# Vector engine start-up ordering against the first item's row gathers in the expert loop

A Trainium2 kernel in raw Bass, reviewed for correctness before it was run.

## The reference

~~~python
import math
import jax, jax.numpy as jnp
from jax import lax
import numpy as np
D_MODEL = 1024
BATCH = 1
SEQ = 1024
DEPTH = 1
CHUNK = 64
POOL_WIDTH = D_MODEL // 2
POOL_WINDOWS = (2, 4, 8, 16)
N_POOL_GROUPS = len(POOL_WINDOWS)
POOL_GROUP = POOL_WIDTH // N_POOL_GROUPS
ATTN_WIDTH = D_MODEL - POOL_WIDTH
HEAD_DIM = 64
N_HEADS = ATTN_WIDTH // HEAD_DIM
Q_BLOCK = 128
IN_WIDTH = POOL_WIDTH + 3 * ATTN_WIDTH + N_HEADS
N_EXPERTS = 32
TOP_K = 4
D_EXPERT = D_MODEL
SWIGLU_LIMIT = 7.0
SWIGLU_ALPHA = 1.702
EXPERT_BLOCK = 128
RMS_EPS = 1e-5
kernel_name = 'hybrid_pool_fox_moe_block'
def rms_norm(x, g):
    xf = x.astype(jnp.float32)
    y = xf * lax.rsqrt(jnp.mean(xf * xf, axis=-1, keepdims=True) + RMS_EPS)
    return (y * g.astype(jnp.float32)).astype(x.dtype)
def pool_mixer(u, w_pool, pool_scale):
    B, S, _ = u.shape
    uf = u.astype(jnp.float32)
    cs = jnp.cumsum(uf, axis=1)
    t = jnp.arange(S)
    outs = []
    for gi, w in enumerate(POOL_WINDOWS):
        sl = slice(gi * POOL_GROUP, (gi + 1) * POOL_GROUP)
        c = cs[:, :, sl]
        lower = jnp.pad(c[:, :S - w], ((0, 0), (w, 0), (0, 0)))
        cnt = jnp.minimum(t + 1, w).astype(jnp.float32)
        outs.append((c - lower) / cnt[None, :, None] - uf[:, :, sl])
    p = jnp.stack(outs, axis=2).astype(u.dtype)
    y = jnp.einsum('bsgc,gcd->bsgd', p, w_pool).reshape(B, S, POOL_WIDTH)
    return y * pool_scale
def forgetting_attention(q, k, v, log_f):
    B, H, S, Dh = q.shape
    c = jnp.cumsum(log_f, axis=-1)
    kf = k.astype(jnp.float32)
    key_pos = jnp.arange(S)
    scale = HEAD_DIM ** -0.5
    def block(i):
        start = i * Q_BLOCK
        qb = lax.dynamic_slice_in_dim(q, start, Q_BLOCK, axis=2).astype(jnp.float32)
        cb = lax.dynamic_slice_in_dim(c, start, Q_BLOCK, axis=2)
        logits = jnp.einsum('bhqd,bhkd->bhqk', qb, kf) * scale + cb[..., :, None] - c[..., None, :]
        q_pos = start + jnp.arange(Q_BLOCK)
        mask = key_pos[None, :] <= q_pos[:, None]
        logits = jnp.where(mask, logits, -jnp.inf)
        p = jax.nn.softmax(logits, axis=-1)
        return jnp.einsum('bhqk,bhkd->bhqd', p.astype(v.dtype), v)
    out = lax.map(block, jnp.arange(S // Q_BLOCK))
    return jnp.moveaxis(out, 0, 2).reshape(B, H, S, Dh)
def clamped_swiglu(a):
    x_glu, x_lin = a[..., :D_EXPERT], a[..., D_EXPERT:]
    x_glu = jnp.minimum(x_glu, SWIGLU_LIMIT)
    x_lin = jnp.clip(x_lin, -SWIGLU_LIMIT, SWIGLU_LIMIT)
    return x_glu * jax.nn.sigmoid(SWIGLU_ALPHA * x_glu) * (x_lin + 1.0)
def moe_ffn(h, w_router, b_router, w_up, b_up, w_down, b_down):
    B, S, D = h.shape
    T = B * S
    hf = h.reshape(T, D)
    logits = (hf @ w_router).astype(jnp.float32) + b_router.astype(jnp.float32)
    top_vals, top_idx = lax.top_k(logits, TOP_K)
    gates = jax.nn.softmax(top_vals, axis=-1)
    n_assign = T * TOP_K
    flat_e = top_idx.reshape(-1).astype(jnp.int32)
    flat_tok = jnp.arange(n_assign, dtype=jnp.int32) // TOP_K
    order = jnp.argsort(flat_e)
    sorted_e = flat_e[order]
    sorted_tok = flat_tok[order]
    sorted_gate = gates.reshape(-1)[order]
    counts = jnp.bincount(flat_e, length=N_EXPERTS)
    starts = jnp.cumsum(counts) - counts
    padded = (counts + EXPERT_BLOCK - 1) // EXPERT_BLOCK * EXPERT_BLOCK
    pad_ends = jnp.cumsum(padded)
    pad_starts = pad_ends - padded
    dest = pad_starts[sorted_e] + (jnp.arange(n_assign, dtype=jnp.int32) - starts[sorted_e])
    n_rows = n_assign + N_EXPERTS * EXPERT_BLOCK
    n_blocks = n_rows // EXPERT_BLOCK
    row_tok = jnp.full((n_rows,), T, jnp.int32).at[dest].set(sorted_tok)
    row_gate = jnp.zeros((n_rows,), jnp.float32).at[dest].set(sorted_gate)
    block_e = jnp.minimum(
        jnp.searchsorted(pad_ends, jnp.arange(n_blocks) * EXPERT_BLOCK, side='right'),
        N_EXPERTS - 1)
    h_pad = jnp.concatenate([hf, jnp.zeros((1, D), hf.dtype)], axis=0)
    xs = h_pad[row_tok].reshape(n_blocks, EXPERT_BLOCK, D)
    def expert_block(args):
        xb, e = args
        a = xb @ w_up[e] + b_up[e]
        return clamped_swiglu(a) @ w_down[e] + b_down[e]
    ys = lax.map(expert_block, (xs, block_e)).reshape(n_rows, D)
    contrib = ys.astype(jnp.float32) * row_gate[:, None]
    out = jax.ops.segment_sum(contrib, row_tok, num_segments=T + 1)[:T]
    return out.reshape(B, S, D).astype(h.dtype)
def setup_inputs(seed: int = 0) -> dict:
    key = jax.random.key(seed)
    ks = jax.random.split(key, 16)
    f32 = jnp.float32
    L = DEPTH
    def nrm(k, shape, scale):
        return jax.random.normal(k, shape, f32) * scale
    return {
        'x': nrm(ks[0], (BATCH, SEQ, D_MODEL), 1.0),
        'g_mix': 1.0 + nrm(ks[1], (L, D_MODEL), 0.05),
        'w_in': nrm(ks[2], (L, D_MODEL, IN_WIDTH), D_MODEL ** -0.5),
        'b_forget': 2.0 + nrm(ks[3], (L, N_HEADS), 0.5),
        'w_pool': nrm(ks[4], (L, N_POOL_GROUPS, POOL_GROUP, POOL_GROUP), POOL_GROUP ** -0.5),
        'pool_scale': 1.0 + nrm(ks[5], (L, POOL_WIDTH), 0.1),
        'w_out': nrm(ks[6], (L, D_MODEL, D_MODEL), D_MODEL ** -0.5),
        'g_ffn': 1.0 + nrm(ks[7], (L, D_MODEL), 0.05),
        'w_router': nrm(ks[8], (L, D_MODEL, N_EXPERTS), D_MODEL ** -0.5),
        'b_router': nrm(ks[9], (L, N_EXPERTS), 0.01),
        'w_up': nrm(ks[10], (L, N_EXPERTS, D_MODEL, 2 * D_EXPERT), D_MODEL ** -0.5),
        'b_up': nrm(ks[11], (L, N_EXPERTS, 2 * D_EXPERT), 0.01),
        'w_down': nrm(ks[12], (L, N_EXPERTS, D_EXPERT, D_MODEL), D_EXPERT ** -0.5),
        'b_down': nrm(ks[13], (L, N_EXPERTS, D_MODEL), 0.01),
        'g_final': 1.0 + nrm(ks[14], (D_MODEL,), 0.05),
    }
def reference(x, g_mix, w_in, b_forget, w_pool, pool_scale, w_out, g_ffn,
              w_router, b_router, w_up, b_up, w_down, b_down, g_final):
    B, S, D = x.shape
    for l in range(DEPTH):
        h = rms_norm(x, g_mix[l])
        proj = h @ w_in[l]
        o = POOL_WIDTH
        u = proj[..., :o]
        q = proj[..., o:o + ATTN_WIDTH]
        k = proj[..., o + ATTN_WIDTH:o + 2 * ATTN_WIDTH]
        v = proj[..., o + 2 * ATTN_WIDTH:o + 3 * ATTN_WIDTH]
        f_logit = proj[..., o + 3 * ATTN_WIDTH:]
        to_heads = lambda t: t.reshape(B, S, N_HEADS, HEAD_DIM).transpose(0, 2, 1, 3)
        log_f = jax.nn.log_sigmoid(f_logit.astype(jnp.float32) + b_forget[l].astype(jnp.float32))
        log_f = log_f.transpose(0, 2, 1)
        y_pool = pool_mixer(u, w_pool[l], pool_scale[l])
        y_attn = forgetting_attention(to_heads(q), to_heads(k), to_heads(v), log_f)
        y_attn = y_attn.transpose(0, 2, 1, 3).reshape(B, S, ATTN_WIDTH)
        x = x + jnp.concatenate([y_pool, y_attn], axis=-1) @ w_out[l]
        h2 = rms_norm(x, g_ffn[l])
        x = x + moe_ffn(h2, w_router[l], b_router[l], w_up[l], b_up[l], w_down[l], b_down[l])
    return rms_norm(x, g_final)
_drawn_inputs = setup_inputs
def setup_inputs(seed=0):
    import zlib
    import numpy as np
    out = dict(_drawn_inputs(seed))
    spreads = {}
    factors = {'b_up': 8.0, 'b_down': 8.0}
    for name, (base, spread) in spreads.items():
        noise = np.random.default_rng([zlib.crc32(name.encode()), seed]).standard_normal(out[name].shape)
        drawn = base * np.exp(spread * noise) if base else spread * noise
        out[name] = __import__('jax').numpy.asarray(drawn.astype(out[name].dtype))
    for name, factor in factors.items():
        out[name] = (out[name] * factor).astype(out[name].dtype)
    return out
~~~

## The kernel before

This version failed with a data race:

~~~text
RaceCondition: Single-core race (core 0)
WRITE(row_index_next_2912) without proper synchronization with prior op READ(row_index_next_2912) that updates rows1_landed to 16, but this WRITE only waited on rows1_landed >= 0.
Prior Instruction I-3172 :  PL DMACopy out=[dt.float32@xg_rows1_2906_set:[[1056, 32], [1, 1056]]] in=[dt.float32@h2g_d_set:[[1056, 1024], [1, 1056]], dt.uint32@row_index_next_2912_set+1:[[2, 32], [1, 1]], R[Pool_last_row]] queue=qPoolDynamic mode=Copy oob_is_err=False cce_op=AluOpType.bypass single_packet=False ant_dge_precooked=False  update:S[rows1_landed]+=16
Current Instruction I-4503 : DVE TensorTensor wait:S[index_sum_done]>=R[DVE_tmp_4429] out=[dt.uint32@row_index_next_2912_set:[[2, 128], [1, 2]]] in=[dt.float32@row_index_sum_2911_set:[[2, 128], [1, 2]], dt.float32@ps_set+2049:[[4096, 128], [2, 2]]] op=AluOpType.add  update:S[index_done]++1
~~~

Parts that the change does not touch are left out, as marked.

~~~python
from contextlib import ExitStack, nullcontext
import numpy as np
import concourse.bass as bass
from concourse import mybir
F32 = mybir.dt.float32
F32R = mybir.dt.float32r
BF16 = mybir.dt.bfloat16
I32 = mybir.dt.int32
U32 = mybir.dt.uint32
ALU = mybir.AluOpType
ACT = mybir.ActivationFunctionType
AX = mybir.AxisListType
P = 128
D = 1024
S = 1024
KT = D // P
NT = S // P
PW = 512
NG = 4
PAD = 16
AW = 512
HD = 64
NH = AW // HD
NE = 32
TOPK = 4
EPS = 1e-5
LIMIT = 7.0
ALPHA = 1.702
NEG = -1.0e30
CW = 512
NCH = 6
SLOTS = 160
MAX_ITEMS = 57 + 3
ITEMS = 64
WIDTHS = (128, 136, 152, SLOTS)
NCLS = len(WIDTHS)
NFULL = 7
NOBODY = 8192.0
ROW = D + NE
# ... lines 40 to 52 left out
def build(nc, x, g_mix, w_in, b_forget, w_pool, pool_scale, w_out, g_ffn, w_router, b_router,
          w_up, b_up, w_down, b_down, g_final, ident_in, out):
    ctx = ExitStack()
    with ctx:
        def sem(name):
            return ctx.enter_context(nc.semaphore(name))
        x_rows = x.rearrange("b s d -> (b s) d")
        out_rows = out.rearrange("b s d -> (b s) d")
        qk_d = nc.dram_tensor("qk_d", [2, 2, AW, S], F32).ap()
        v_d = nc.dram_tensor("v_d", [S, AW], F32).ap()
        negc_d = nc.dram_tensor("negc_d", [NH, 2, S], F32).ap()
        yp_d = nc.dram_tensor("yp_d", [PW, S], F32).ap()
        h2g_d = nc.dram_tensor("h2g_d", [S, ROW], F32).ap()
        acc_d = nc.dram_tensor("acc_d", [S, D], F32).ap()
# ... lines 67 to 81 left out
        ps = ctx.enter_context(nc.psum_tensor("ps", [P, 8 * 512], F32))
# ... lines 83 to 96 left out
        QS = [m.take(f"q_stack{i}", [P, S], F32R) for i in range(2)]
        KS = [m.take(f"k_stack{i}", [P, S], F32R) for i in range(2)]
# ... lines 99 to 124 left out
        QK_ROWS = HD + 2
        QA = [m.take(f"q_and_ones{i}", [P, S], F32R, at=u_at + 4 * S * i) for i in range(2)]
        KA = [m.take(f"k_rest_and_neg_c{i}", [P, S], F32R, at=u_at + 4 * S * (2 + i)) for i in range(2)]
        VH = [m.take(f"v_head{i}", [P, NT, HD], F32, at=pout_at + 4 * NT * HD * i) for i in range(2)]
# ... lines 129 to 138 left out
        N_V, N_U, N_Q, GRP = 0, NT, NT + 8, NT + 24
# ... lines 140 to 157 left out
        W_SLOT, REST_SLOT = (0, 1, 2, 1), (None, 3, 0, 3)
# ... lines 159 to 178 left out
        POOL_DONE = []
# ... lines 180 to 567 left out
        QT = 2 * NT
        ORDER = (7, 0, 6, 1, 5, 2, 4, 3)
        TB = 3 * NT
        OUTER, INNER = 0, 1
# ... lines 572 to 582 left out
        P_AHEAD = (2, 1)
# ... lines 584 to 814 left out
        BIGI = 4096
        DISP_CONSTS = 8 + NFULL + len(WIDTHS)
# ... lines 817 to 857 left out
        RV = 6
# ... lines 859 to 886 left out
        N_CLS, N_ROW = 6, 21
# ... lines 888 to 921 left out
        BLK = (P, SLOTS - P)
# ... lines 923 to 928 left out
        s_ix = sem("index_done")
        s_rw = [sem(f"rows{b}_landed") for b in range(2)]
        s_xt = sem("x_transposed")
        s_xe = [sem("xg_even_done"), sem("xg_odd_done")]
# ... lines 933 to 959 left out
        GLU = (0, 2)
        with nc.Block() as block:
# ... lines 962 to 985 left out
            def _(sp):
# ... lines 987 to 1000 left out
                for c in range(NCH):
                    if c == 1:
                        n_items = sp.value_load(nit[0:1, NCLS - 1:NCLS], min_val=NE, max_val=MAX_ITEMS)
                        sp.wait_ge(s_rw[0], 16)
                    sp.dma_start(raw[c][:], item_chunk(e0, c)).then_inc(s_raw[c], 16)
                with sp.Fori(0, n_items - 1) as i:
# ... lines 1007 to 1018 left out
            def _(pool):
# ... lines 1020 to 1060 left out
                def gather(i):
                    pool.wait_ge(s_ix, i + 1)
                    pool.reg_add(last_row, rows_less_2, 1)
                    for b in range(2):
                        pool.indirect_dma_start(out=rows[b][0:BLK[b], :], out_offset=None, in_=h2g_d,
                                                in_offset=bass.IndirectOffsetOnAxis(ap=ixn[0:BLK[b], b:b + 1], axis=0),
                                                bounds_check=last_row, oob_is_err=False).then_inc(s_rw[b], 16)
                pool.sem_inc(s_sd, 1)
                pool.wait_ge(s_z, 3)
# ... lines 1070 to 1073 left out
                n_items = pool.value_load(nit[0:1, NCLS - 1:NCLS], min_val=NE, max_val=MAX_ITEMS)
                pool.wait_ge(s_rw[1], 16)
                with pool.Fori(0, n_items - 1) as i:
                    gather(i + 1)
# ... lines 1078 to 1214 left out
                                   scale=1.0 / D).then_inc(s_fa2, 1)
                x_evac(act, 0, 0, 1)
                act.wait_ge(s_zy, 2)
                by_width(act, ends, item)
                for i in range(NT):
                    act.wait_ge(s_fl[i // 4], 64)
                    row_scale(ac[i][:], i)
                y_bias(last_item(act), SLOTS)
                for b in range(2):
                    act.wait_ge(s_fy, 3 + b)
                    row_scale(yr[b][:], NT + b)
            @block.vector
            def _(dve):
                step = [0]
                def done(ins):
                    step[0] += 1
                    ins.then_inc(s_dv, 1)
                    dve.wait_ge(s_dv, step[0])
                def residual(i, half):
                    c = slice(half * 512, (half + 1) * 512)
                    dve.wait_ge(s_og, 2 * i + half + 1)
                    dve.wait_ge(s_xr[i % 2], 16 * (i // 2 + 1))
                    if i >= 4:
                        dve.wait_ge(s_as[i % 4], 16 * (i // 4))
                    dve.tensor_tensor(x2[i % 4][:, c], psum[2 * (i % 2) + half][:], xr[i % 2][:, c], ALU.add).then_inc(s_x2, 1)
                def scaled(i, half):
                    c = slice(half * 512, (half + 1) * 512)
                    if i >= 4 and half == 0:
                        dve.wait_ge(s_hs[i % 4], 16 * (i // 4))
                    dve.wait_ge(s_x2, 2 * i + half + 1)
                    dve.tensor_tensor(h2r[i % 4][:, c], x2[i % 4][:, c], gfr[:, c], ALU.mult).then_inc(s_hg, 1)
                def rstd(i):
                    dve.wait_ge(s_xs, 2 * i + 2)
                    dve.reciprocal(rst2[:, i:i + 1], tiny[:, 4:5]).then_inc(s_xi, 1)
                def choose(i):
                    n = RV * i
                    dve.wait_ge(s_rl, i + 1)
                    dve.wait_ge(s_xi, i + 1)
                    dve.scalar_tensor_tensor(out=lg[:, i, :], in0=psum[6][:, 0:NE], scalar=rst2[:, i:i + 1], in1=brr[:],
                                             op0=ALU.mult, op1=ALU.add).then_inc(s_rv, 1)
                    dve.wait_ge(s_rv, n + 1)
                    dve.max(top8[:, i, :], lg[:, i, :]).then_inc(s_rv, 1)
                    dve.wait_ge(s_rv, n + 2)
                    dve.max_index(ix8[:], top8[:, i, :], lg[:, i, :]).then_inc(s_rv, 1)
                    dve.wait_ge(s_rv, n + 3)
                    dve.tensor_copy(ixf[:], ix8[:, 0:TOPK]).then_inc(s_rv, 1)
                    dve.wait_ge(s_rv, n + 4)
                    dve.tensor_tensor(ohe[:], ioe[:].unsqueeze(1).to_broadcast([P, TOPK, NE]),
                                      ixf[:].unsqueeze(2).to_broadcast([P, TOPK, NE]), ALU.is_equal).then_inc(s_rv, 1)
                    dve.wait_ge(s_rv, n + 5)
                    with nc.allow_low_precision(reason="a sum of four values that are 0 or 1, one at most 1"):
                        dve.tensor_reduce(msk[:, i, :], ohe[:].rearrange("p j e -> p e j"), AX.X, ALU.add).then_inc(s_rv, 1)
                def per_item(col):
                    return col.unsqueeze(2).to_broadcast([NE, NCLS, ITEMS])
                dve.wait_ge(s_mc, 64)
                dve.wait_ge(s_io, 1)
                for i in range(NT + 1):
                    if i < NT:
                        residual(i, 0)
                        scaled(i, 0)
                    if i >= 1:
                        rstd(i - 1)
                    if i >= 2:
                        choose(i - 2)
                    if i < NT:
                        residual(i, 1)
                        scaled(i, 1)
                choose(NT - 1)
                dve.tensor_tensor(ex[:], lg[:], top8[:, :, 0:1].to_broadcast([P, NT, NE]), ALU.subtract).then_inc(s_gl, 1)
                items = ioi[0:NE, :]
                count, over, rest = sm[:, 0:1], sm[:, 1:2], sm[:, 2:3]
                dve.wait_ge(s_dc, DISP_CONSTS)
                dve.wait_ge(s_dp, 1)
                dve.memset(hx[:, 0:1], 0.0)
                done(dve.tensor_copy(count, psum[1][0:NE, 0:1]))
                done(dve.tensor_scalar(gq[:], thr[:, 0:NFULL], count, None, ALU.is_lt))
                done(dve.tensor_reduce(over, gq[:], AX.X, ALU.add))
                done(dve.scalar_tensor_tensor(out=rest, in0=over, scalar=-float(SLOTS), in1=count, op0=ALU.mult, op1=ALU.add))
                dve.tensor_scalar(hx[:, NCLS:NCLS + 1], over, 1.0, None, ALU.add)
                done(dve.tensor_scalar(hx[:, 1:NCLS], thr[:, NFULL:], rest, None, ALU.is_gt))
                done(dve.tensor_tensor(cc[:], hx[:, 1:NCLS + 1], hx[:, 0:NCLS], ALU.subtract))
                assert step[0] == N_CLS
                dve.wait_ge(s_ex, 1)
                dve.tensor_tensor(ex[:], ex[:], msk[:], ALU.mult).then_inc(s_gv, 1)
                dve.wait_ge(s_dp, 3)
                done(dve.tensor_scalar(cu[:], psum[3][0:NE, NCLS:2 * NCLS], 1.0, None, ALU.max))
                dve.tensor_copy(cb[:, 0:1], cu[:, 0:1])
                done(dve.tensor_tensor(cb[:, 1:], cu[:, 1:], cu[:, 0:NCLS - 1], ALU.add))
                done(dve.tensor_tensor(cb[:, 2:], cb[:, 2:], cb[:, 0:NCLS - 2], ALU.add))
                done(dve.tensor_tensor(st[:], cb[:], cu[:], ALU.subtract))
                done(dve.tensor_tensor(st[:], psum[3][0:NE, 0:NCLS], st[:], ALU.add))
                done(dve.tensor_tensor(en[:], st[:], cc[:], ALU.add))
                done(dve.tensor_tensor(ina[:], items.unsqueeze(1).to_broadcast([NE, NCLS, ITEMS]), per_item(st[:]), ALU.is_ge))
                done(dve.tensor_tensor(inb[:], items.unsqueeze(1).to_broadcast([NE, NCLS, ITEMS]), per_item(en[:]), ALU.is_ge))
                done(dve.tensor_tensor(ina[:], ina[:], inb[:], ALU.subtract))
                done(dve.tensor_reduce(tsum[:], ina[:].rearrange("e c i -> e i c"), AX.X, ALU.add))
                dve.scalar_tensor_tensor(out=row2[:, 1, :], in0=items, scalar=st[:, NCLS - 1:NCLS], in1=ina[:, NCLS - 1, :],
                                         op0=ALU.subtract, op1=ALU.mult)
                dve.tensor_scalar(row2[:, 0, :], tsum[:], ecol[:], None, ALU.mult)
                done(dve.tensor_tensor(part[:], tsum[:], ina[:, NCLS - 1, :], ALU.subtract))
                done(dve.scalar_tensor_tensor(out=row2[:, 1, :], in0=part[:], scalar=over, in1=row2[:, 1, :], op0=ALU.mult,
                                              op1=ALU.add))
                done(dve.tensor_scalar(tsum[:], tsum[:], NOBODY, None, ALU.mult))
                done(dve.scalar_tensor_tensor(out=row2[:, 1, :], in0=row2[:, 1, :], scalar=float(SLOTS), in1=tsum[:],
                                              op0=ALU.mult, op1=ALU.subtract))
                dve.tensor_scalar(nit[:, NCLS:], cb[:, NCLS - 1:], -1.0, None, ALU.add)
                done(dve.tensor_copy(nit[:, 0:NCLS], cb[:]))
                assert step[0] == N_ROW
                dve.wait_ge(s_gv, 1)
                dve.tensor_reduce(gsum[:, :, 0:1].rearrange("p i a -> p (i a)"), ex[:], AX.X, ALU.add).then_inc(s_gv, 1)
                dve.wait_ge(s_gv, 2)
                dve.reciprocal(gsum[:, :, 1:2], gsum[:, :, 0:1]).then_inc(s_gv, 1)
                dve.wait_ge(s_gv, 3)
                dve.tensor_tensor(gall[:], ex[:], gsum[:, :, 1:2].to_broadcast([P, NT, NE]), ALU.mult).then_inc(s_gv, 2)
                mk = msk[:].rearrange("p i e -> p (i e)")
                pm = posm[:].rearrange("p i e -> p (i e)")
                dve.wait_ge(s_dp, 2)
                done(dve.scalar_tensor_tensor(out=pm, in0=psum[0][:, 0:NT * NE], scalar=1.0, in1=mk,
                                              op0=ALU.add, op1=ALU.mult))
                dve.tensor_scalar(pm, pm, -1.0, None, ALU.add)
                dve.wait_ge(s_dp, 5)
                done(dve.tensor_copy(tab[:], psum[4][:, 0:ITEMS]))
                done(dve.tensor_scalar(tbf[:], psum[4][:, ITEMS:2 * ITEMS], NOBODY, None, ALU.add))
                dve.sem_inc(s_tb, 1)
                def bias_tables():
                    dve.wait_ge(s_dp, 4)
                    dve.tensor_copy(bup[:, 0:KT, :], psum[2][:, 0:KT * NE].rearrange("p (t e) -> p t e", t=KT))
                    dve.tensor_scalar(bup[:, KT:, :], psum[2][:, KT * NE:].rearrange("p (t e) -> p t e", t=KT), 1.0, None, ALU.add)
                    dve.tensor_copy(bdt[:], psum[1][:, 0:KT * NE].rearrange("p (t e) -> p t e", t=KT))
                    dve.tensor_tensor(pme[:], ident[:, 0:NE], ident[:, NE:2 * NE], ALU.add)
                    dve.wait_ge(s_bh, 1)
                    done(dve.tensor_tensor(bdn_r[NE:2 * NE, :], bdn[NE:2 * NE, :], bdn_r[NE:2 * NE, :].bitcast(F32), ALU.subtract))
                    dve.sem_inc(s_bt, 1)
                dve.sem_inc(s_cur, 1)
                dve.sem_inc(s_hf, 1)
                dve.memset(gn[:], 0.0).then_inc(s_gn, 1)
                def position_col(i):
                    e = dve.value_load(tab[0:1, bass.ds(i, 1)], min_val=0, max_val=NE - 1)
                    dve.wait_ge(s_ip, i + 1)
                    dve.tensor_scalar(pcol[:].unsqueeze(2), posm[:, :, bass.ds(e, 1)], tbf[:, bass.ds(i, 1)], None,
                                      ALU.subtract).then_inc(s_pc, 1)
                    dve.wait_ge(s_pc, i + 1)
                    for t in range(NT):
                        last = dve.tensor_scalar(sel[:, t, 0:SLOTS], ios[:], pcol[:, t:t + 1], None, ALU.is_equal)
                    last.then_inc(s_sel, 1)
                def index(i):
                    dve.wait_ge(s_ip, i + 2)
                    dve.tensor_scalar(ixs[:], psum[4][:, 0:4].rearrange("p (b a) -> p b a", a=2)[:, :, 0], float(BIGI), None,
                                      ALU.add).then_inc(s_is, 1)
                    dve.wait_ge(s_is, i + 1)
                    dve.tensor_tensor(ixn[:], ixs[:], psum[4][:, 0:4].rearrange("p (b a) -> p b a", a=2)[:, :, 1],
                                      ALU.add).then_inc(s_ix, 1)
                def x_in(i):
                    e = dve.value_load(tab[0:1, bass.ds(i, 1)], min_val=0, max_val=NE - 1)
                    for b in range(2):
                        dve.wait_ge(s_rw[b], 16 * i + 16)
                    dve.wait_ge(s_cur, i + 1)
                    for b in range(2):
                        dve.tensor_copy(gn[0:BLK[b], b:b + 1], rows[b][0:BLK[b], bass.ds(e + D, 1)]).then_inc(s_gn, 1)
                    x_evac(dve, i, 1)
                def weight_rest(i, c):
                    for q in range(4):
                        dve.wait_ge(s_wa, 8 * i + 4 * (c - 4) + q + 1)
                        dve.tensor_tensor(quarter(wlo[c - 4], q), quarter(raw[c], q), quarter(wlo[c - 4], q).bitcast(F32),
                                          ALU.subtract).then_inc(s_wb, 1)
                def hidden_rest(i, part):
                    dve.wait_ge(s_uh, 2 * i + part + 1)
                    h = slice(4 * part, 4 * part + 4)
                    dve.tensor_tensor(ul[:, h, :], hid[:, h, 0:P], uh[:, h, :].bitcast(F32), ALU.subtract).then_inc(s_ul, 1)
                def evac(i, w, c, e):
                    dve.wait_ge(s_pd, i * NCH + (c + 1))
                    part = c // 2
                    if c in GLU:
                        dve.wait_ge(s_hf, 2 * i + part + 1)
                        for t in range(4):
                            last = dve.tensor_scalar(gl[:, t, 0:w], psum[2 * (c % 2) + t // 2][:, (t % 2) * w:(t % 2 + 1) * w],
                                                     bup[:, 4 * part + t, bass.ds(e, 1)], LIMIT, ALU.add, ALU.min)
                        last.then_inc(s_evd, 1)
                        return
                    for t in range(4):
                        last = dve.tensor_scalar(ln_[:, t, 0:w], psum[2 * (c % 2) + t // 2][:, (t % 2) * w:(t % 2 + 1) * w],
                                                 bup[:, KT + 4 * part + t, bass.ds(e, 1)], LIMIT + 1.0, ALU.add, ALU.min)
                    last.then_inc(s_evd, 1)
                    dve.wait_ge(s_evd, 4 * i + c + 1)
                    dve.scalar_tensor_tensor(out=tm[:, :, 0:w], in0=ln_[:, :, 0:w], scalar=1.0 - LIMIT, in1=gl[:, :, 0:w],
                                             op0=ALU.max, op1=ALU.mult).then_inc(s_tm, 1)
                    dve.wait_ge(s_tm, 2 * i + part + 1)
                    dve.wait_ge(s_sg, 2 * i + part + 1)
                    dve.tensor_tensor(hid[:, 4 * part:4 * part + 4, 0:w], tm[:, :, 0:w], sg[:, :, 0:w],
                                      ALU.mult).then_inc(s_hf, 1)
                position_col(0)
                index(0)
                bias_tables()
                e = dve.value_load(tab[0:1, 0:1], min_val=0, max_val=NE - 1)
                ends = class_ends(dve)
                n_items = ends[-1]
                dve.wait_ge(s_rw[0], 16)
                dve.wait_ge(s_gn, 1)
                dve.tensor_copy(gn[:, 0:1], rows[0][:, bass.ds(e + D, 1)]).then_inc(s_gn, 1)
                x_evac(dve, 0, 1, 1)
                def item(i, w):
                    e = dve.value_load(tab[0:1, bass.ds(i, 1)], min_val=0, max_val=NE - 1)
                    with before_last(dve, i, w, n_items):
                        position_col(i + 1)
                    evac(i, w, 0, e)
                    if w == P:
                        dve.tensor_copy(selx[:], pme[:, bass.ds(e, 1)].to_broadcast([P, P])).then_inc(s_bs, 1)
                    dve.wait_ge(s_sd, i + 1)
                    dve.wait_ge(s_ye, 4 * i + 1)
                    dve.wait_ge(s_eva, 2 * i + 2)
                    dve.wait_ge(s_gn, 2 * i + 2)
                    dve.wait_ge(s_ix, i + 1)
                    dve.tensor_copy(ixc[:], ixn[:])
                    dve.tensor_copy(gc[:], gn[:]).then_inc(s_cur, 1)
                    with before_last(dve, i, w, n_items):
                        index(i + 1)
                    for c in range(1, 4):
                        evac(i, w, c, e)
                        if w == P:
                            if c == 1:
                                weight_rest(i, 4)
                                hidden_rest(i, 0)
                            elif c == 2:
                                weight_rest(i, 5)
                            else:
                                hidden_rest(i, 1)
                    if w > P:
                        dve.sem_inc(s_wb, 8)
                        dve.sem_inc(s_ul, 2)
                    with before_last(dve, i, w, n_items):
                        x_in(i + 1)
                def scaled_rows(dst, src, j):
                    dve.wait_ge(s_fa2, 2 * j + 2)
                    dve.reciprocal(fs[:, 2 * NT + 4 + j:2 * NT + 5 + j], fs[:, NT + 2 + j:NT + 3 + j]).then_inc(s_fr, 1)
                    dve.wait_ge(s_fr, j + 1)
                    dve.scalar_tensor_tensor(out=dst, in0=src, scalar=fs[:, 2 * NT + 4 + j:2 * NT + 5 + j],
                                             in1=gfin[:], op0=ALU.mult, op1=ALU.mult).then_inc(s_fo, 1)
                by_width(dve, ends, item)
                dve.wait_ge(s_gf, 16)
                for i in range(NT):
                    scaled_rows(ac[i][:], ac[i][:], i)
                last = last_item(dve)
                dve.wait_ge(s_ar, 32)
                for half in range(2):
                    for b in range(2):
                        dve.wait_ge(s_yt, last * 4 + (2 * half + b + 2))
                        h = slice(half * 512, half * 512 + 512)
                        dve.scalar_tensor_tensor(out=yr[b][0:BLK[b], h], in0=psum[4 + 2 * half + b][0:BLK[b], :],
                                                 scalar=gc[0:BLK[b], b:b + 1], in1=arow[b][0:BLK[b], h], op0=ALU.mult,
                                                 op1=ALU.add).then_inc(s_fy, 1)
                for b in range(2):
                    scaled_rows(yr[b][:], yr[b][:], NT + b)
            @block.tensor
            def _(pe):
                pe.wait_ge(s_mc, 32)
                def out_proj(i, half, between):
                    tok = slice(i * P, (i + 1) * P)
                    if i == 0:
                        pe.wait_ge(s_ol, 3 * NH // 2)
                    if i >= 2:
                        pe.wait_ge(s_x2, 2 * (i - 2) + half + 1)
                    o = psum[2 * (i % 2) + half][:]
                    for k in range(KT):
                        hi = yp_hi[:, k, tok] if k < 4 else ya_hi[:, k - 4, tok]
                        lo = yp_lo[:, k, tok] if k < 4 else ya_lo[:, k - 4, tok]
                        pe.matmul(o, hi, raw_r[half][:, k, :], start=(k == 0), stop=False)
                        pe.matmul(o, hi, raw_r[4 + half][:, k, :], start=False, stop=False)
                        last = pe.matmul(o, lo, raw_r[half][:, k, :], start=False, stop=(k == KT - 1))
                        between(k)
                    last.then_inc(s_og, 1)
                def h2_transpose(i, k):
                    b, j = divmod(k, 4)
                    if j == 0:
                        pe.wait_ge(s_hg, 2 * i + b + 1)
                        if i >= 1:
                            pe.wait_ge(s_te, 2 * (i - 1) + b + 1)
                    last = pe.transpose(psum[4 + b][:, j * P:(j + 1) * P], h2r[i % 4][:, k * P:(k + 1) * P], ident[:])
                    if j == 3:
                        last.then_inc(s_tt, 1)
                def route(i, k):
                    if k == 0:
                        if i == 0:
                            pe.wait_ge(s_mc, 64)
                        else:
                            pe.wait_ge(s_rv, RV * (i - 1) + 1)
                    if k % 4 == 0:
                        pe.wait_ge(s_te, 2 * i + k // 4 + 1)
                    last = pe.matmul(psum[6][:, 0:NE], h2t[i % 2][:, k, :], wr[:, k, :], start=(k == 0), stop=(k == KT - 1))
                    if k == KT - 1:
                        last.then_inc(s_rl, 1)
                def second_half(i):
                    return lambda k: h2_transpose(i, k + 1) if 3 <= k < 7 else None
                def first_half_and_route(i):
                    def between(k):
                        if i >= 1:
                            route(i - 1, k)
                        if k >= 4:
                            h2_transpose(i, k - 4)
                    return between
                for i in range(NT):
                    out_proj(i, 0, second_half(i - 1) if i >= 1 else lambda k: None)
                    out_proj(i, 1, first_half_and_route(i))
                for k in range(4):
                    route(NT - 1, k)
                for k in range(4, KT):
                    h2_transpose(NT - 1, k)
                for k in range(4, KT):
                    route(NT - 1, k)
                pe.wait_ge(s_dc, DISP_CONSTS)
                pe.wait_ge(s_rv, RV * NT)
                for i in range(NT):
                    last = pe.matmul(psum[1][0:NE, 0:1], msk[:, i, :], onb[:, 0:1], start=(i == 0), stop=(i == NT - 1))
                last.then_inc(s_dp, 1)
                for i in range(NT):
                    o = psum[0][:, i * NE:(i + 1) * NE]
                    for j in range(i):
                        pe.matmul(o, onb[:], msk[:, j, :], start=(j == 0), stop=False)
                    last = pe.matmul(o, tri[:], msk[:, i, :], start=(i == 0), stop=True)
                last.then_inc(s_dp, 1)
                pe.wait_ge(s_dv, N_CLS)
                pe.matmul(psum[3][0:NE, 0:NCLS], trif[0:NE, 0:NE], cc[:], start=True, stop=True)
                pe.matmul(psum[3][0:NE, NCLS:2 * NCLS], onf[0:NE, 0:NE], cc[:], start=True, stop=True).then_inc(s_dp, 1)
                pe.wait_ge(s_dl, 48)
                for t in range(2 * KT):
                    pe.transpose(psum[2][:, t * NE:(t + 1) * NE], bul[:, t * P:(t + 1) * P], ident[0:NE, 0:NE])
                for t in range(KT):
                    last = pe.transpose(psum[1][:, t * NE:(t + 1) * NE], bdn[0:NE, t * P:(t + 1) * P], ident[0:NE, 0:NE])
                last.then_inc(s_dp, 1)
                pe.wait_ge(s_dv, N_ROW)
                pe.matmul(psum[4][:, 0:2 * ITEMS], onf[0:NE, :], row2[:].rearrange("e a i -> e (a i)"), start=True,
                          stop=True).then_inc(s_dp, 1)
                def index_product(i):
                    pe.wait_ge(s_sel, i + 1)
                    for b in range(2):
                        for t in range(NT):
                            last = pe.matmul(psum[4][:, 2 * b:2 * b + 2], sel[:, t, b * P:(b + 1) * P], tok2[:, t, :],
                                             start=(t == 0), stop=(t == NT - 1))
                    last.then_inc(s_ip, 1)
                def x_rows_ready(i):
                    for b in range(2):
                        pe.wait_ge(s_rw[b], 16 * i + 16)
                    pe.wait_ge(s_ix, i + 1)
                def x_transpose(k, blocks=2):
                    for b in range(blocks):
                        c = (2 * b + k % 2) * P
                        last = pe.transpose(psum[4 + k // 2][:, c:c + P], rows[b][:, k * P:(k + 1) * P], ident[:])
                    if k % 2 == 1:
                        last.then_inc(s_xt, 1)
                def group(i, w, c):
                    if c == 0:
                        pe.wait_ge(s_eva, 2 * i + 1)
                        pe.wait_ge(s_xe[0], 2 * i + 2)
                        pe.wait_ge(s_xe[1], 2 * i + 2)
                    elif c == 1:
                        pe.wait_ge(s_eva, 2 * i + 2)
                    else:
                        pe.wait_ge(s_evd, 4 * i + c - 1)
                    pe.wait_ge(s_raw[c], 16 * i + 16)
                    for t in range(4):
                        o = psum[2 * (c % 2) + t // 2][:, (t % 2) * w:(t % 2 + 1) * w]
                        for k in range(KT):
                            last = pe.matmul(o, raw[c][:, k, t * P:(t + 1) * P], xg[:, k, 0:w],
                                             start=(k == 0), stop=(k == KT - 1))
                    last.then_inc(s_pd, 1)
                def down(i, w, x_next):
                    def products(c, t, part):
                        o = psum[2 * (c % 2) + t // 2][:, (t % 2) * w:(t % 2 + 1) * w]
                        for k in range(4 * part, 4 * part + 4):
                            last = pe.matmul(o, raw[c][:, k, t * P:(t + 1) * P], hid[:, k, 0:w],
                                             start=(k == 0), stop=(k == KT - 1))
                        return last
                    pair = 0
                    for part in range(2):
                        pe.wait_ge(s_hf, 2 * i + part + 2)
                        for c in (4, 5):
                            if part == 0:
                                pe.wait_ge(s_evd, 4 * i + c - 1)
                                pe.wait_ge(s_raw[c], 16 * i + 16)
                            for t in (0, 2):
                                if x_next:
                                    x_transpose(pair)
                                    pair += 1
                                products(c, t, part)
                    for c in (4, 5):
                        for t in (1, 3):
                            products(c, t, 0)
                            last = products(c, t, 1)
                            if c == 5 and t == 1:
                                last.then_inc(s_dt, 1)
                        last.then_inc(s_pd, 1)
                def split_down(i):
                    for part in range(2):
                        pe.wait_ge(s_ul, 2 * i + part + 1)
                        for c in (4, 5):
                            if part == 0:
                                pe.wait_ge(s_evd, 4 * i + c - 1)
                                pe.wait_ge(s_raw[c], 16 * i + 16)
                            o, lo = psum[2 * (c % 2)][:], wlo[c - 4]
                            for k in range(4 * part, 4 * part + 4):
                                if k % 2 == 0:
                                    pe.wait_ge(s_wc, 8 * i + 4 * (c - 4) + k // 2 + 1)
# ... lines 1616 to 1633 left out
                n_items = ends[-1]
                pe.wait_ge(s_rw[0], 16)
                pe.wait_ge(s_ix, 1)
                for k in range(KT):
# ... lines 1638 to 1677 left out
_INS = ["x", "g_mix", "w_in", "b_forget", "w_pool", "pool_scale", "w_out", "g_ffn", "w_router", "b_router",
        "w_up", "b_up", "w_down", "b_down", "g_final"]
def kernel(**inputs):
# ... lines 1681 to 1684 left out
    for name in _INS + ["identity"]:
        a = np.eye(P, dtype=np.float32) if name == "identity" else np.ascontiguousarray(inputs[name])
        arrays[f"in_{name}"] = a
        args.append(nc.dram_tensor(f"in_{name}", a.shape, mybir.dt.from_np(a.dtype), kind="ExternalInput").ap())
    args.append(nc.dram_tensor("out_0", (1, S, D), F32, kind="ExternalOutput").ap())
# ... lines 1690 to 1693 left out
~~~

## The change

The first expert item is 128 slots wide, so its start-up needs only row block 0, and every engine but Pool waits for that block alone. The change makes the Vector engine also wait for the first gather of block 1 before it enters the item loop. That gather must have finished with `ixn` before the next item's indices are written over it. The wait comes after the first item's x evacuation, so that work is not delayed by the second gather.

~~~diff
--- before.py
+++ after.py
@@ -1411,8 +1411,9 @@
                 dve.wait_ge(s_rw[0], 16)
                 dve.wait_ge(s_gn, 1)
                 dve.tensor_copy(gn[:, 0:1], rows[0][:, bass.ds(e + D, 1)]).then_inc(s_gn, 1)
                 x_evac(dve, 0, 1, 1)
+                dve.wait_ge(s_rw[1], 16)
                 def item(i, w):
                     e = dve.value_load(tab[0:1, bass.ds(i, 1)], min_val=0, max_val=NE - 1)
                     with before_last(dve, i, w, n_items):
                         position_col(i + 1)
~~~

## The check

The check is the build for the chip, then a run in the instruction-level simulator with its race detector on. The run must end, and the outputs must be finite and agree with the reference within bounds. The ways it can end:

A. it passes
B. a data race: two accesses to the same memory (SBUF, PSUM or DRAM) that nothing orders, a PSUM bank conflict among them
C. a semaphore race: a wait that different increments can meet, or an increment or clear that is not ordered with a wait and can change what the wait sees
D. deadlock or hang: instructions wait on each other for ever, whether the build finds the cycle, the simulator stops, or the run times out
E. NaN or inf turns up in an output or on the way
F. wrong values: finite, but they differ from the reference by more than the check allows
G. a read of memory that was never written or still holds another tile's data, or an access out of bounds
H. the build refuses the kernel: no space, an operand or instruction that the hardware rules do not allow, or a check of the builder such as low-precision accumulation
I. the chip stops the program with an error

## The review, before the run

**Reported conflict: `ixn`.** `index(i)` on the Vector engine writes it. Pool's `gather(i)` reads it as the offsets of two DMAs, column 0 and column 1, which add 16 to `s_rw[0]` and `s_rw[1]`. The copy into `ixc` also reads it.

- Write to gather: `pool.wait_ge(s_ix, i + 1)` covers it.
- Gather(0) to `index(1)`: this was the hole. The Vector engine had waited on `s_rw[0]` only, while the column-1 DMA signals `s_rw[1]`. It now passes `dve.wait_ge(s_rw[1], 16)` before `by_width(dve, ends, item)`, so both DMAs have landed before any item body runs on the Vector engine.
- Gather(i) to `index(i + 1)` for i >= 1: item i-1 ends with `x_in(i)`, which waits `s_rw[b] >= 16*i+16` for both b. For i = 1 that is 32, met before `index(2)` in item 1. Every trip is covered.
- Copy into `ixc` to the next write: both are on the Vector engine. The write also waits for `s_is`, raised by a later instruction than the copy.

**Can 16 or 32 be met by the wrong DMA?** The Trainium skill's DMA page warns that two transfers in flight on one semaphore can mix their counts.

- On `s_rw[1]`, Pool itself waits for 16 before the loop that issues gather(1). Gather(1) also needs `s_ix >= 2`, which the Vector engine raises only after the new wait.
- On `s_rw[0]`, `s_ix >= 2` follows the Vector engine's wait for 16.
- Later trips: `s_ix >= i + 2` comes after `x_in(i)` has seen both counts. At most one gather per semaphore is in flight.

**Deadlock.** The Vector engine now waits for gather(0), block 1. That gather needs `s_ix >= 1`, raised by `index(0)` earlier in the same stream. `gather` issues b = 0 and b = 1 back to back with no wait between them. The existing `dve.wait_ge(s_rw[0], 16)` already needs that call to have begun, so the new wait needs nothing more from Pool. It closes no cycle.

**`rows[0]` reuse.** Gather(1) writes it after `s_ix >= 2`. By then the Vector engine has run `x_evac(dve, 0, 1, 1)`, which should wait for the transposes. Item 0 has also waited `s_gn >= 2`, so the gate-column read is over.

**`rows[1]` reuse.** Nothing visible reads it for item 0: `x_evac` runs with one block and only gate column 0 is copied. Its first reader is item 1. `x_rows_ready(1)` and `x_in(1)` both wait for 32. Pool's own wait orders the two gather writes.

**Counts on `s_gn`.** The memset gives 1 and the first copy 2, which item 0 awaits. `x_in(1)` adds two, making 4, which item 1 awaits. These are unchanged and agree.

**First item's width.** `cu` is at least 1 in every class, so item 0 belongs to class 0 and is 128 wide. It reads only `xg[:, k, 0:128]`. Column 1 of `gn` is zero from the memset.

**PSUM bank 4.** The start-up transposes wait `s_ix >= 1`, so `index(0)` has finished reading the index product. Later ones wait `s_ix >= i + 1`. The change does not touch this.

**Numerics, shapes, build.** The change is one semaphore wait of a form used throughout. It alters no value, shape, dtype or allocation, and reads no new memory.

**Least trusted.** The earlier run stopped in item 0, so whatever follows `index(1)` was not reached in that run. Parts of Pool's scatter, the initial fill of `rows[1]`, the body of `x_evac` and the tail are left out. A second ordering fault exposed by the one-block start would show there. The visible paths that use block 1 all wait for it by item number, so no concrete second conflict emerges.

Chances: A 87%, B 6%, C 1%, D 1%, E 1%, F 2%, G 1%, H 0.5%, I 0.5%.

Forecast: A

## The result

The version passed the check. It also gave the right result on a Trainium2 chip.

## Why

The race report fixes the fault. The pending read is Pool's gather through column 1 of `ixn`: its offsets are `row_index_next_2912_set+1` with pattern `[[2, 32], [1, 1]]`. It takes `rows1_landed` to 16, so it is the first gather of block 1, from `gather(0)`.

The write is the `ALU.add` into `ixn` inside `index`. It had waited only for `rows1_landed >= 0`. Any write from `index(2)` on follows `x_in(1)`, which waits for 32 on both landing semaphores. `index(0)` precedes the gather through `pool.wait_ge(s_ix, i + 1)`. So the write is `index(1)`, in item 0.

**`ixn`, first hand-over.** In the earlier version the Vector engine passed `dve.wait_ge(s_rw[0], 16)` and entered the items. That count speaks only for the column-0 DMA. The column-1 DMA signals `s_rw[1]`, and its read of `ixn` could still be open. Pool's `pool.wait_ge(s_rw[1], 16)` held back Pool's next gather, not the Vector write. The added `dve.wait_ge(s_rw[1], 16)` stands in the Vector stream before `by_width(dve, ends, item)`, so it precedes `index(1)`.

**`ixn`, later hand-overs.** `x_in(i + 1)` at the end of item i waits `16 * i + 32` on both semaphores, for `gather(i + 1)`. `index(i + 2)` comes in the next item. Only the first trip had lacked this, because the start-up replaces `x_in(0)` with a one-block version.

**Counts.** A second transfer on `s_rw[1]` cannot help reach 16. `gather(1)` needs `s_ix >= 2`, and the Vector engine raises that only in `index(1)`, after the new wait.

**No cycle.** `gather(0)` needs `s_ix >= 1`. `index(0)` raises it earlier in the Vector stream than the new wait. Two small slips would have closed a cycle (both not run):
- With the wait placed before `index(0)`, the Vector engine would stand ahead of its own increment, while Pool's `gather(0)` waited for that increment.
- With 32 in place of 16, the Vector wait would stand before `index(1)`, while the gather that brings the count to 32 waited for `s_ix >= 2` from `index(1)`.

A wait placed after `index(1)` would leave the reported race in place (not run).

**`rows[0]` and the gate column.** `gather(1)` overwrites `rows[0]` after `s_ix >= 2`. Before `index(1)`, the Vector engine runs `evac(i, w, 0, e)`. That waits for `s_pd`, raised by the first matmul group, which itself waits for both `s_xe` counts, named for the x evacuation (the lines that raise them are left out). The gate-column copy is covered by `dve.wait_ge(s_gn, 2 * i + 2)`, which is 2 for item 0.

**Block 1 of item 0.** `ALU.max` with 1.0 in `cu` gives class 0 at least one item, so item 0 is 128 wide. Nothing printed reads `rows[1]` for it. `x_rows_ready(1)` and `x_in(1)` wait for 32.

The two runs differ in one line: without it the detector stopped the kernel, and with it the check passed. What they do not settle is the cost of the wait, and which left-out lines order the remaining buffers. For those buffers the pass shows that the detector found nothing and the values agreed, not what orders them.

## On a chip

The chip run gave the right result, but one right run does not by itself prove an ordering, since a race can happen to come out right. The ordering rests on the Trainium skill's DMA page: only the full 16 says that a transfer has landed, and two transfers in flight on one semaphore can fill each other's counts. The printed code keeps at most one gather in flight on each of `s_rw[0]` and `s_rw[1]`.

## The review in hindsight

The forecast was right. The deciding step was tying each column of `ixn` to its own semaphore: "The Vector engine had waited on `s_rw[0]` only, while the column-1 DMA signals `s_rw[1]`." It then checked that later trips get the same order from `x_in`, and that nothing the new wait needs comes after it in the Vector stream.

One step was looser than it had to be. For `rows[0]` the review said that `x_evac(dve, 0, 1, 1)` "should wait for the transposes", and so leaned on a function whose body is left out. Printed code gives a second chain: `evac(i, w, 0, e)` comes before `index(i + 1)` and waits for `s_pd`. The group that raises it waits for both `s_xe[0]` and `s_xe[1]`. The lines that raise those two are left out, so this chain rests partly on them too. The conclusion stands.

## What to carry to other kernels

When start-up code handles only part of what the steady loop handles, list every wait that the shortened version drops, and ask which buffers those waits protected besides the data they name. Here a wait for unused rows had also protected the index table their gather read. When two DMAs read one table and signal two semaphores, whoever rewrites the table must be ordered after both, and a wait on another engine does not stand in for that unless that engine then signals the writer. Before adding a wait, check that its signal depends on nothing later in the same stream.
